# A change to a kernel

A Trainium2 kernel in Tile. Each change is traced through the code before it is run; then its result is given, and at the end why.

## The inputs

From the reference program:

~~~python
D_MODEL = 2048
BATCH = 1
SEQ = 256
DEPTH = 2
CHUNK = 64
Q_BLOCK = 128
HEAD_DIM = 128
N_HEADS = D_MODEL // HEAD_DIM
SB_HEADS = N_HEADS // 2
DIFF_HEADS = N_HEADS - SB_HEADS
SB_DIM = HEAD_DIM
DIFF_QK_DIM = HEAD_DIM // 2
DIFF_V_DIM = HEAD_DIM
ROT_DIM = DIFF_QK_DIM // 4
ROPE_THETA = 500000.0
SB_WIDTH = SB_HEADS * SB_DIM
DIFF_QK_WIDTH = DIFF_HEADS * 2 * DIFF_QK_DIM
DIFF_V_WIDTH = DIFF_HEADS * DIFF_V_DIM
MIX_WIDTH = SB_WIDTH + DIFF_V_WIDTH
IN_WIDTH = 3 * SB_WIDTH + 2 * DIFF_QK_WIDTH + DIFF_V_WIDTH
D_FF = (-(-8 * D_MODEL // 3) + 255) // 256 * 256
EPS = 1e-6
kernel_name = "stickbreak_diffattn_hybrid_encoder"
_drawn_inputs = setup_inputs
def setup_inputs(seed: int = 0) -> dict:
    key = jax.random.key(seed)
    ks = jax.random.split(key, 16)
    f32 = jnp.float32
    def nrm(k, shape, fan_in):
        return jax.random.normal(k, shape, f32) * (fan_in ** -0.5)
    def gain(k, shape):
        return 1.0 + 0.02 * jax.random.normal(k, shape, f32)
    return {
        "x": jax.random.normal(ks[0], (BATCH, SEQ, D_MODEL), f32),
        "w_in": nrm(ks[1], (DEPTH, D_MODEL, IN_WIDTH), D_MODEL),
        "w_o": nrm(ks[2], (DEPTH, MIX_WIDTH, D_MODEL), MIX_WIDTH),
        "sb_out_norm": gain(ks[3], (DEPTH, SB_HEADS, SB_DIM)),
        "diff_subln": gain(ks[4], (DEPTH, DIFF_HEADS, DIFF_V_DIM)),
        "lambda_q1": 0.1 * jax.random.normal(ks[5], (DEPTH, DIFF_QK_DIM), f32),
        "lambda_k1": 0.1 * jax.random.normal(ks[6], (DEPTH, DIFF_QK_DIM), f32),
        "lambda_q2": 0.1 * jax.random.normal(ks[7], (DEPTH, DIFF_QK_DIM), f32),
        "lambda_k2": 0.1 * jax.random.normal(ks[8], (DEPTH, DIFF_QK_DIM), f32),
        "pre_mix_norm": gain(ks[9], (DEPTH, D_MODEL)),
        "post_mix_norm": gain(ks[10], (DEPTH, D_MODEL)),
        "pre_ffn_norm": gain(ks[11], (DEPTH, D_MODEL)),
        "post_ffn_norm": gain(ks[12], (DEPTH, D_MODEL)),
        "w_gate": nrm(ks[13], (DEPTH, D_MODEL, D_FF), D_MODEL),
        "w_up": nrm(ks[14], (DEPTH, D_MODEL, D_FF), D_MODEL),
        "w_down": nrm(ks[15], (DEPTH, D_FF, D_MODEL), D_FF),
    }
def setup_inputs(seed=0):
    import zlib
    import numpy as np
    out = dict(_drawn_inputs(seed))
    spreads = {}
    factors = {'sb_out_norm': 3.381, 'diff_subln': 4.005, 'post_ffn_norm': 3.664}
    for name, (base, spread) in spreads.items():
        noise = np.random.default_rng([zlib.crc32(name.encode()), seed]).standard_normal(out[name].shape)
        drawn = base * np.exp(spread * noise) if base else spread * noise
        out[name] = __import__('jax').numpy.asarray(drawn.astype(out[name].dtype))
    for name, factor in factors.items():
        out[name] = (out[name] * factor).astype(out[name].dtype)
    return out
~~~

## The kernel

This version passes the check below. Parts that the changes do not touch are left out, as marked.

~~~python
import math
from contextlib import ExitStack
import concourse.bass as bass
import concourse.tile as tile
from concourse import mybir
from concourse._compat import with_exitstack
from concourse.masks import make_identity
F32 = mybir.dt.float32
F32R = mybir.dt.float32r
BF16 = mybir.dt.bfloat16
AF = mybir.ActivationFunctionType
ALU = mybir.AluOpType
AX = mybir.AxisListType
PSUM = bass.MemoryType.PSUM
P = 128
D = 2048
S = 256
L = 2
NT = S // P
KT = D // P
NH = 8
FF = 5632
CW = 512
EPS = 1e-6
NEG = -1e30
LOOKAHEAD = 4
PACE = 2
DEFER_ACT = 7
# ... lines 29 to 35 stand in the diff
SEVEN = (2, 4, 5, 6)
FIRST_SEVEN = (4, 6)
FIRST_ORDER = (0, 1, 3, 2, 7, 4, 6, 5)
FORM_AT = {1: 4, 2: 6, 4: 5, 5: 2}
DOWN_SEVEN = (3, 6, 9, 12, 15, 18)
WARM = 13
LEVEL = 232
EARLY = 4
X_BACK = 12
def lambda_init(layer):
    return 0.8 - 0.6 * math.exp(-0.3 * layer)
def weight_order():
    order = []
    def queue_pair(name, l, kp, c):
        order.append((name, l, kp, c))
        return len(order) - 1
    plan = []
    sevens, plain = set(), set()
    for l in range(L):
        lay = {"in": {}, "o": {}, "gate": {}, "up": {}, "down": {}}
        for n, (ca, cb) in enumerate(PAIRS):
            for kp in IN_ORDER if n else range(KT // 2):
                lay["in"][ca, kp] = queue_pair("w_in", l, kp, ca)
                lay["in"][cb, kp] = queue_pair("w_in", l, kp, cb)
                if kp in IN_NOW[l][n]:
                    plain.add(lay["in"][cb, kp])
        order_o = [(c, kp) for kp in KP_O for c in (0, 1)]
        order_o += [(c, kp) for c in (2, 3) for kp in range(KT // 2)]
        lay["order_o"] = order_o
        for c, kp in order_o:
            lay["o"][c, kp] = queue_pair("w_o", l, kp, c)
        for c in range(FF // CW):
            for kp in FIRST_ORDER if c == 0 else range(KT // 2):
                lay["gate"][c, kp] = queue_pair("w_gate", l, kp, c)
                lay["up"][c, kp] = queue_pair("w_up", l, kp, c)
                if kp in (FIRST_SEVEN if c == 0 else SEVEN):
                    sevens.add(lay["up"][c, kp])
        for half in range(2):
            for kp in range(FF // P // 2):
                for c in (2 * half, 2 * half + 1):
                    lay["down"][c, kp] = queue_pair("w_down", l, kp, c)
                if kp in DOWN_SEVEN:
                    sevens.add(lay["down"][2 * half + 1, kp])
        plan.append(lay)
    return order, plan, sevens, plain
def weights_laid_out(inputs):
    import numpy as np
    order = weight_order()[0]
    out = np.empty((len(order), P, 2 * CW), np.float32)
    for o, (name, l, kp, c) in zip(out, order):
        w = inputs[name][l, kp * 2 * P : (kp + 1) * 2 * P, c * CW : (c + 1) * CW]
        o[...] = w.reshape(2, P, CW).transpose(1, 0, 2).reshape(P, 2 * CW)
    return out
# ... lines 89 to 95 stand in the diff
        self.passing = self.more("passing")
        self.sums = self.more("sums")
        self.late = None
    def more(self, what):
        return self.tc.alloc_tile_pool(name=f"{self.name}_{what}", bufs=4, reuse_waits="tile")
    def end_of_sums(self):
        self.sums.release()
        self.sums = None
        self.late = self.more("late")
    def tile(self, *args, **kw):
        for tags, pool in ((self.PASSING, self.passing), (self.SUMS, self.sums), (self.LATE, self.late)):
            if kw["tag"] in tags:
                return pool.tile(*args, **kw)
        return self.lasting.tile(*args, **kw)
    def release(self):
        for pool in (self.late, self.passing, self.lasting):
            pool.release()
@with_exitstack
def kernel_body(
    ctx: ExitStack,
    tc: tile.TileContext,
    x: bass.AP,
    lambda_q1: bass.AP,
    lambda_k1: bass.AP,
    lambda_q2: bass.AP,
    lambda_k2: bass.AP,
    post_mix_norm: bass.AP,
    post_ffn_norm: bass.AP,
    rope: bass.AP,
    x_columns: bass.AP,
    gain_columns: bass.AP,
    weights_in_turn: bass.AP,
    out: bass.AP,
):
    nc = tc.nc
    const = ctx.enter_context(tc.tile_pool(name="const", bufs=1))
    small = ctx.enter_context(tc.tile_pool(name="small", bufs=4))
    wpool = ctx.enter_context(tc.tile_pool(name="wpool", bufs=1))
    ps = ctx.enter_context(tc.tile_pool(name="ps", bufs=1, space=PSUM))
    def acc_bank(name):
        return ps.tile([P, CW], F32, tag="acc", bufs=4, name=name)
    def bank(name):
        return ps.tile([P, CW], F32, tag="b", bufs=3, name=name)
    def last_bank(name):
        return ps.tile([P, CW], F32, tag="o", bufs=1, name=name)
    def four_banks(odd, names):
        makers = (bank, bank, bank, last_bank) if odd else (acc_bank,) * 4
        return [make(n) for make, n in zip(makers, names)]
# ... lines 144 to 148 left out
    def fetch(upto):
        while len(raws) < min(upto, len(stream)):
# ... lines 151 to 162 left out
            raw = wpool.tile([P, 2, CW], F32, tag="raw", bufs=4, name=f"raw{i}")
# ... lines 164 to 166 left out
    def summed(i):
        sums[i] = mix_raw[0].tile([P, 2, CW], F32, tag="T", bufs=mix_raw[2], name=f"T{i}")
        loads.append(nc.sync.dma_start(sums[i], stream[i]))
        nc.gpsimd.dma_start(sums[i][:, 0, :], stream[i - 1][:, 0, :], accum_op=ALU.add)
    mix_pool = [None]
    mix_raw = [None, 0, 0, 0]
    def mixed_weights(i):
        g, u = raws[i - 1], raws[i]
        hi = wpool.tile([P, 2, CW], F32R, tag="hi", bufs=6, name=f"hi{i}")
# ... lines 176 to 181 left out
        if i in plain:
            nc.vector.tensor_tensor(out=u[:, 0, :], in0=g[:, 0, :], in1=u[:, 0, :], op=ALU.add)
        split(hi, lo, u)
        t2 = u[:, 1, :]
        nc.vector.tensor_tensor(out=t2, in0=u[:, 0, :], in1=t2, op=ALU.add)
        nc.vector.tensor_tensor(out=g[:, 0, :], in0=t2, in1=g[:, 0, :], op=ALU.subtract)
        nc.vector.tensor_tensor(out=g[:, 1, :], in0=t2, in1=g[:, 1, :], op=ALU.add)
# ... lines 189 to 193 left out
    def feed(upto):
        fetch(upto)
        while fed[0] < min(upto, len(stream)):
# ... lines 197 to 202 left out
            hi = wpool.tile([P, 2, CW], F32R, tag="hi", bufs=6, name=f"hi{i}")
# ... lines 204 to 224 left out
    def load_x(t, h, src=None):
        cols = slice(h * D // 2, (h + 1) * D // 2)
# ... lines 227 to 241 left out
    spare = bank("spare")
# ... lines 243 to 246 left out
    ident = const.tile([P, P], F32, name="ident")
    make_identity(nc, ident)
# ... lines 249 to 253 left out
    lamsign = const.tile([P, L, 4], F32, name="lamsign")
    def late_constants(pool):
# ... lines 256 to 267 left out
        nc.vector.tensor_copy(ident16, ident)
        nc.gpsimd.memset(hidden, NEG)
# ... lines 270 to 272 left out
        nc.gpsimd.memset(lamsign, 1.0)
        lprod = pool.tile([P, 2, L * 64], F32, tag="t2", name="lprod")
        lsum = pool.tile([P, 2, L], F32, tag="t2", name="lsum")
        for i in range(2):
            nc.vector.tensor_tensor(out=lprod[:, i, :], in0=lams[:, 2 * i, :], in1=lams[:, 2 * i + 1, :], op=ALU.mult)
            nc.vector.tensor_reduce(
                out=lsum[:, i, :], in_=lprod[:, i, :].rearrange("p (l d) -> p l d", l=L), axis=AX.X, op=ALU.add
            )
        nc.scalar.activation(lsum, lsum, AF.Exp)
        for l in range(L):
            c0 = 80 + l * NH
            nc.vector.tensor_scalar_mul(gains[:, c0 : c0 + NH], gains[:, c0 : c0 + NH], 1.0 - lambda_init(l))
            for q in range(2):
                col = lamsign[:, l, 2 * q + 1 : 2 * q + 2]
# ... lines 287 to 290 left out
    nc.gpsimd.memset(eps, EPS)
    def rsqrt(dst, src, inv, nm):
        n = dst.shape[-1]
        m = small.tile([P, 2, 4], F32, tag="rsq", bufs=4, name=f"rsq_{nm}")
        u, ms = m[:, 0, 0:n], m[:, 1, 0:n]
        nc.scalar.activation(u, src, AF.Ln, scale=inv, bias=eps)
        nc.scalar.activation(dst, u, AF.Exp, scale=-0.5)
        nc.vector.tensor_scalar(out=ms, in0=src, scalar1=inv, scalar2=EPS, op0=ALU.mult, op1=ALU.add)
        nc.vector.tensor_tensor(out=u, in0=dst, in1=dst, op=ALU.mult)
        nc.vector.tensor_tensor(out=u, in0=u, in1=ms, op=ALU.mult)
        nc.vector.tensor_scalar(out=u, in0=u, scalar1=-0.5, scalar2=1.5, op0=ALU.mult, op1=ALU.add)
        nc.vector.tensor_tensor(out=dst, in0=dst, in1=u, op=ALU.mult)
    def transposed(t, g0, tiles, cols=range(4)):
        for cg in cols:
            pb = bank(f"xT_ps{t}_{cg}")
            for j in range(4):
                k = cg * 4 + j
                nc.tensor.transpose(pb[:, j * P : (j + 1) * P], x_part(t, k * P, P), ident)
            for j in range(4):
                k = cg * 4 + j
                rounded = nc.scalar.activation(
                    tiles[k][:, 0, t * P : (t + 1) * P], pb[:, j * P : (j + 1) * P], AF.Copy, scale=gains[:, g0 + k : g0 + k + 1]
                )
            for j in range(4):
                k = cg * 4 + j
                rest = nc.vector.scalar_tensor_tensor(
                    out=tiles[k][:, 1, t * P : (t + 1) * P],
                    in0=pb[:, j * P : (j + 1) * P],
                    scalar=gains[:, g0 + k : g0 + k + 1],
                    in1=tiles[k][:, 0, t * P : (t + 1) * P].bitcast(F32),
                    op0=ALU.mult,
                    op1=ALU.subtract,
                )
        return rounded, rest
    def x_tiles(nm):
        return [x_pool[0].tile([P, 2, S], F32R, tag="xT", bufs=KT, name=f"{nm}_{k}") for k in range(KT)]
    def inv_rms(t, pool, nm, parts=None):
        ss = small.tile([P, 1], F32, tag="ssx", name=f"ssx_{nm}_{t}")
        part = small.tile([P, 4], F32, tag="ssp", name=f"ssp_{nm}_{t}")
        for h in range(4):
            if parts is None:
                junk = pool.tile([P, CW], F32, tag="t2", name=f"junk_{nm}_{t}_{h}")
                nc.scalar.activation(junk, x_part(t, h * CW, CW), AF.Square, accum_out=part[:, h : h + 1])
            else:
                nc.scalar.activation(parts[h], parts[h], AF.Square, accum_out=part[:, h : h + 1])
        nc.vector.tensor_reduce(out=ss, in_=part, axis=AX.X, op=ALU.add)
        rs = small.tile([P, 3], F32, tag="rs", bufs=4, name=f"rs_{nm}_{t}")
        rsqrt(rs[:, 0:1], ss, 1.0 / D, f"{nm}_{t}")
# ... lines 339 to 345 stand in the diff
    def start(gen, n=1):
        running.append([clock[0] + n, gen])
# ... lines 348 to 356 stand in the diff
                except StopIteration:
                    running.remove(e)
    def run_until(done):
        while not done():
            tick()
    def unit(accs, stat, i, kp, toks, first, last, ahead=LOOKAHEAD):
        hi, lo = weights(i, ahead)
        for kk in range(2):
            tick()
            k = 2 * kp + kk
            for t in toks:
                st = stat[k]
                sh, sl = st[:, 0, t * P : (t + 1) * P], st[:, 1, t * P : (t + 1) * P]
                a = accs[t]
                nc.tensor.matmul(a, sh, hi[:, kk, :], start=first and kk == 0, stop=False)
                nc.tensor.matmul(a, sh, lo[:, kk, :], start=False, stop=False)
                nc.tensor.matmul(a, sl, hi[:, kk, :], start=False, stop=last and kk == 1)
    def evac_chunk(pool, acc, mg, ssm, gpost, c, t, nm):
        junk = pool.tile([P, CW], F32, tag="t2", name=f"jm_{nm}_{t}_{c}")
        nc.scalar.activation(junk, acc, AF.Square, accum_out=ssm[t][:, c : c + 1])
        if c % 2 == 0:
            mg[t, c // 2] = pool.tile([P, 2, CW], F32, tag="qk", bufs=4, name=f"mg_{nm}_{t}_{c}")
        m = mg[t, c // 2][:, c % 2, :]
        nc.vector.tensor_tensor(out=m, in0=acc, in1=gpost[:, c * CW : (c + 1) * CW], op=ALU.mult)
    def evac_sum(pool, acc, mg, ssm, gpost, c, t, nm):
        m = mg[t, c // 2][:, c % 2, :]
        nc.vector.tensor_tensor(out=m, in0=acc, in1=m, op=ALU.add)
        junk = pool.tile([P, CW], F32, tag="t2", name=f"jm_{nm}_{t}_{c}")
        nc.scalar.activation(junk, m, AF.Square, accum_out=ssm[t][:, c : c + 1])
        nc.vector.tensor_tensor(out=m, in0=m, in1=gpost[:, c * CW : (c + 1) * CW], op=ALU.mult)
    def rescale(mg, ssm, t, nm, then=None):
        tot = small.tile([P, 2], F32, tag="tot", name=f"tot_{nm}_{t}")
        nc.vector.tensor_reduce(out=tot[:, 0:1], in_=ssm[t], axis=AX.X, op=ALU.add)
        rsqrt(tot[:, 1:2], tot[:, 0:1], 1.0 / D, f"{nm}_{t}_p")
        for c in range(4):
            sl = x_part(t, c * CW, CW)
            nc.vector.scalar_tensor_tensor(
                out=sl, in0=mg[t, c // 2][:, c % 2, :], scalar=tot[:, 1:2], in1=sl, op0=ALU.mult, op1=ALU.add
            )
            if then is not None:
                then(t, c)
    def store(t, c):
        cols = slice(c * CW, (c + 1) * CW)
        nc.sync.dma_start(ov[t][:, cols], x_part(t, c * CW, CW))
    def norm_pair(pool, ob, mix, mixed, h0, gcol, nm):
        ss = small.tile([P, 4], F32, tag="oss", name=f"oss_{nm}")
        for i in range(4):
            junk = pool.tile([P, CW], F32, tag="t2", name=f"jo_{nm}_{i}")
            nc.scalar.activation(junk[:, 0:P], ob[:, i * P : (i + 1) * P], AF.Square, accum_out=ss[:, i : i + 1])
        yield
        rs = small.tile([P, 4], F32, tag="ors", name=f"ors_{nm}")
        rsqrt(rs, ss, 1.0 / P, nm)
        on = pool.tile([P, 4, P], F32, tag="t2", name=f"on_{nm}")
        nc.vector.tensor_tensor(
            out=on, in0=ob.rearrange("p (i d) -> p i d", i=4), in1=rs.unsqueeze(2).to_broadcast([P, 4, P]), op=ALU.mult
        )
        yield
        yield
        while not clear(2):
            yield 1
        for j in range(2):
            mix[h0 + j] = pool.tile([P, 2, S], F32R, tag="mix" + nm[0], bufs=NH, name=f"mix_{nm}_{j}")
        pb = bank(f"oT_ps_{nm}")
        for i in range(4):
            nc.tensor.transpose(pb[:, i * P : (i + 1) * P], on[:, i, :], ident)
        for j in range(2):
            nc.scalar.activation(
                mix[h0 + j][:, 0, :], pb[:, j * S : (j + 1) * S], AF.Copy, scale=gains[:, gcol + j : gcol + j + 1]
            )
            nc.vector.scalar_tensor_tensor(
                out=mix[h0 + j][:, 1, :],
                in0=pb[:, j * S : (j + 1) * S],
                scalar=gains[:, gcol + j : gcol + j + 1],
                in1=mix[h0 + j][:, 0, :].bitcast(F32),
                op0=ALU.mult,
                op1=ALU.subtract,
            )
            mixed.add(h0 + j)
    def attend(pool, kind, l, g, st, mix, mixed):
        for hp in range(2):
            while (hp, 1) not in st["w"] or "v" not in st or not clear(4):
                yield 1
            nm = f"{kind}{l}_{g}_{hp}"
            ob = ps.tile([P, CW], F32, tag="o", bufs=1, name=f"o_{nm}")
            v = st["v"]
            for j in range(2):
                cols = slice((2 * hp + j) * P, (2 * hp + j + 1) * P)
                w = st["w"][hp, j]
                o0 = ob[:, j * S : j * S + P]
                o1 = ob[:, j * S + P : (j + 1) * S]
                nc.tensor.matmul(o0, w[0], v[:, 0, cols], start=True, stop=True)
                nc.tensor.matmul(o1, w[1], v[:, 0, cols], start=True, stop=False)
                nc.tensor.matmul(o1, w[2], v[:, 1, cols], start=False, stop=True)
            yield
            h0 = g * 4 + 2 * hp
            g0 = (64 if kind == "sb" else 80) + l * NH + h0
            yield from norm_pair(pool, ob, mix, mixed, h0 + (0 if kind == "sb" else NH), g0, nm)
    def stick_weights(pool, l, g, st):
        q, k = st["q"], st["k"]
        for hp in range(2):
            nm = f"sb{l}_{g}_{hp}"
            while claims[0] or not clear(10):
                yield 1
            claims[0] += 1
            za, zb = bank(f"za_{nm}"), bank(f"zb_{nm}")
            za3 = za.rearrange("p (h q) -> p h q", h=2)
            zb3 = zb[:, 0:S].rearrange("p (h q) -> p h q", h=2)
            for j in range(2):
                h = 2 * hp + j
                nc.tensor.matmul(
                    za3[:, j, :], k[:, h, 0:P], q[:, h, :], start=j == 0, stop=False, skip_group_check=True
                )
                nc.tensor.matmul(
                    zb3[:, j, :], k[:, h, P:S], q[:, h, P:S], start=j == 0, stop=False, skip_group_check=True
                )
            mask = hidden.unsqueeze(1).to_broadcast([P, 2, P])
            nc.tensor.matmul(za3[:, :, 0:P], ident16, mask, start=False, stop=False, skip_group_check=True)
            nc.tensor.matmul(zb3, ident16, mask, start=False, stop=False, skip_group_check=True)
            a = pool.tile([P, 2 * (S + P)], F32, tag="a", bufs=2, name=f"a_{nm}")
            parts = ((za, a[:, 0 : 2 * S]), (zb[:, 0:S], a[:, 2 * S : 2 * S + S]))
            for z, a_ in parts:
                nc.scalar.activation(a_, z, AF.Abs)
            nc.scalar.activation(a, a, AF.Exp, scale=-1.0)
            yield
            nc.scalar.activation(a, a, AF.Ln, bias=1.0)
            for z, a_ in parts:
                nc.vector.scalar_tensor_tensor(out=a_, in0=z, scalar=0.0, in1=a_, op0=ALU.max, op1=ALU.add)
            yield
            ah = pool.tile([P, 2 * (S + P)], F32R, tag="ah", bufs=1, name=f"ah_{nm}")
            nc.scalar.activation(ah, a, AF.Copy)
            al = pool.tile([P, 2 * (S + P)], F32R, tag="al", bufs=1, name=f"al_{nm}")
            nc.vector.tensor_tensor(out=al, in0=a, in1=ah.bitcast(F32), op=ALU.subtract)
            yield
            yield
            for i, p in enumerate((ah, al)):
                pa, pb = p[:, 0 : 2 * S], p[:, 2 * S : 2 * S + S]
                nc.tensor.matmul(za, negtri, pa, start=False, stop=False, skip_group_check=True)
                nc.tensor.matmul(
# ... lines 495 to 501 stand in the diff
            claims[0] -= 1
            yield
            for j in range(2):
                st["w"][hp, j] = (
                    w[:, j * S : j * S + P],
# ... lines 507 to 585 stand in the diff
        rb = pool.tile([P, NH, 16], F32, tag="rb", bufs=1, name=f"rb_{nm}")
        def table(a, b):
            return rope_sb[:, t, a:b].unsqueeze(1).to_broadcast([P, NH, b - a])
        eng = nc.gpsimd
        eng.tensor_tensor(out=ra, in0=v16, in1=table(0, 16), op=ALU.mult)
        eng.tensor_tensor(out=rb[:, :, 0:8], in0=v16[:, :, 8:16], in1=table(16, 24), op=ALU.mult)
        eng.tensor_tensor(out=rb[:, :, 8:16], in0=v16[:, :, 0:8], in1=table(24, 32), op=ALU.mult)
        eng.tensor_tensor(out=v16, in0=ra, in1=rb, op=ALU.add)
    def opening(pool, accs, xT, stats, sums_of, settle):
        xr = []
        def load():
            kp = len(xr)
            xr.append(pool.tile([P, 2, S], F32, tag="tok", name=f"xr{kp}"))
            nc.sync.dma_start(xr[kp], x_columns[:, 2 * kp : 2 * kp + 2, :])
        def split(k):
            g, src = gains[:, k : k + 1], xr[k // 2][:, k % 2, :]
            nc.scalar.activation(xT[k][:, 0, :], src, AF.Copy, scale=g)
            nc.vector.scalar_tensor_tensor(
                out=xT[k][:, 1, :], in0=src, scalar=g, in1=xT[k][:, 0, :].bitcast(F32), op0=ALU.mult, op1=ALU.subtract
            )
        load()
        both = []
        for i in range(2):
            both.append((
                wpool.tile([P, 2, CW], F32, tag="raw", bufs=4, name=f"raw{i}"),
                wpool.tile([P, 2, CW], F32R, tag="hi", bufs=6, name=f"hi{i}"),
                wpool.tile([P, 2, CW], F32R, tag="lo", bufs=6, name=f"lo{i}"),
            ))
            raws.append(both[i][0])
        for kk in range(2):
            for i in range(2):
                loads.append(nc.sync.dma_start(raws[i][:, kk, :], stream[i][:, kk, :]))
        load()
        fetch(4)
        for kk in range(2):
            split(kk)
            for raw, hi, lo in both:
                nc.scalar.activation(hi[:, kk, :], raw[:, kk, :], AF.Copy)
                nc.vector.tensor_tensor(out=lo[:, kk, :], in0=raw[:, kk, :], in1=hi[:, kk, :].bitcast(F32), op=ALU.subtract)
        for i in range(2):
            ready[i] = both[i][1:]
        fed[0] = 2
        for kp in range(KT // 2):
            if kp:
                split(2 * kp)
                split(2 * kp + 1)
            if kp + 2 < KT // 2:
                load()
                fetch(2 * kp + 6)
            for part in ((0,), (1,)) if kp == KT // 2 - 1 else (range(NT),):
                eight_in(accs, xT, 0, PAIRS[0], kp, part, kp == 0, kp == KT // 2 - 1, 0)
# ... lines 637 to 640 left out
            if kp >= 4 and kp - 4 < len(IN_SEVEN):
                sums_of(IN_SEVEN[kp - 4])
    def first_stats(pool, rs):
        parts = []
        for t in range(NT):
            for h in range(0, 4, 2):
                for j in (h, h + 1):
                    parts.append(pool.tile([P, CW], F32, tag="mixd", bufs=NH, name=f"x0_{t}_{j}"))
                    nc.sync.dma_start(parts[-1], xv[t][:, j * CW : (j + 1) * CW])
                if t == 1 and h == 2:
                    late_constants(pool)
                    rs += [inv_rms(u, pool, "in0", parts[4 * u : 4 * u + 4]) for u in range(NT)]
                    scales(rs)
                yield
    def scales(rs):
        for t in range(NT):
            nc.vector.tensor_scalar_mul(rs[t][:, 1:2], rs[t][:, 0:1], 1.0 / math.sqrt(P))
            nc.vector.tensor_scalar_mul(rs[t][:, 2:3], rs[t][:, 0:1], 1.0 / 8.0)
    def eight_in(accs, xT, l, cc, kp, toks, first, last, ahead=LOOKAHEAD):
        ws = [weights(plan[l]["in"][c, kp], ahead) for c in cc]
        for kk in range(2):
            for t in toks:
                tick()
                st = xT[2 * kp + kk]
                stat = (st[:, 0, t * P : (t + 1) * P], st[:, 1, t * P : (t + 1) * P])
                for col, (hi, lo) in enumerate(ws):
                    product(accs[2 * t + col], stat, (hi[:, kk, :], lo[:, kk, :]), first and kk == 0, last and kk == 1)
    def pair_forms(pool, spool, bufs, tiles, kp, nm):
        f = pool.tile([P, 2, S], F32, tag="t2", name=f"f{nm}_{kp}")
        for kk in range(2):
            st = tiles[2 * kp + kk]
            nc.vector.tensor_tensor(out=f[:, kk, :], in0=st[:, 0, :].bitcast(F32), in1=st[:, 1, :].bitcast(F32), op=ALU.add)
        return token_sums(pool, spool, bufs, f[:, 0, 0:P], f[:, 1, 0:P], f[:, 0, P:S], f[:, 1, P:S], f"{nm}_{kp}")
    def mixer_in(pool, l, rs, xT, mix, mixed):
        heads = {}
        forms = {}
        mix_pool[0] = pool.sums
        def sums_of(kp):
            forms[kp] = pair_forms(pool, pool.sums, len(IN_SEVEN), xT, kp, f"in{l}")
        for n, cc in enumerate(PAIRS):
            banks = [acc_bank(f"in{l}_{c}_{t}") for t in range(NT) for c in cc]
            mine = IN_NOW[l][n]
            w, toks = None, {}
            def settle(t):
                with tc.high_priority(offset=URGENT):
                    for col, c in enumerate(cc):
                        kind, g = divmod(c, 2)
                        src = banks[2 * t + col]
# ... lines 689 to 695 stand in the diff
                            nc.scalar.activation(st["half"][:, t, :], src, AF.Copy, scale=rs[t][:, 0:1])
                            if t == 1:
                                st["v"] = st["half"]
                            continue
                        by = {0: 1, 1: 0, 3: 2, 4: 0}[kind]
                        tok = pool.tile([P, CW], F32, tag="tok", name=f"tok{l}_{c}_{t}")
                        nc.scalar.activation(tok, src, AF.Copy, scale=rs[t][:, by : by + 1])
                        if kind in (3, 4):
                            rotate(pool, tok, t, f"{l}_{c}_{t}")
                        toks[c, t] = tok
            def flip(c, toks):
# ... lines 707 to 713 stand in the diff
                for t in range(NT):
                    while not clear(2):
                        yield 1
                    pb = bank(f"qkT_ps{l}_{c}_{t}")
                    for j in range(4):
                        nc.tensor.transpose(pb[:, j * P : (j + 1) * P], toks[c, t][:, j * P : (j + 1) * P], ident)
                    nc.vector.tensor_copy(tT[:, :, t * P : (t + 1) * P], pb.rearrange("p (h q) -> p h q", h=4))
                    yield 1
                st[key + "done"] = True
                if "qdone" in st and "kdone" in st:
                    if kind < 3:
# ... lines 725 to 731 stand in the diff
            else:
                kps = IN_ORDER if n else tuple(range(KT // 2))
                extra = None
                burst[0] = clock[0] + 4 * kps.index(mine[0]) if mine and n else None
                for j, kp in enumerate(kps):
                    first, last = j == 0, j == len(kps) - 1
                    if n == 0 and 2 <= j < 2 + len(IN_SEVEN):
                        sums_of(IN_SEVEN[j - 2])
                    if kp in mine:
# ... lines 741 to 750 stand in the diff
                                burst[0] = clock[0] + 4 * (len(kps) - 1 - j) + 4 * IN_ORDER.index(IN_NOW[l][n + 1][0])
                            else:
                                pool.end_of_sums()
                        continue
                    if n == 0 and j < 2:
                        if j == 0:
                            for t in range(NT):
                                for kp in kps[:2]:
                                    eight_in(banks, xT, l, cc, kp, (t,), kp == kps[0], False)
                        continue
                    if first or last:
                        for t in range(NT):
                            eight_in(banks, xT, l, cc, kp, (t,), first, last)
                            if last:
                                settle(t)
                    else:
                        eight_in(banks, xT, l, cc, kp, range(NT), first, last)
                    if j == 0 and n == len(PAIRS) - 1:
                        xs[:] = [[pool.tile([P, D // 2], F32, tag="x", bufs=4, name=f"x{l}_{t}_{h}") for h in range(2)] for t in range(NT)]
                        with in_turn():
                            for t, h in ((0, 0), (0, 1), (1, 0), (1, 1)):
                                load_x(t, h, away[-1] if l else None)
            wait = 3
            for c in cc:
                if c // 2 not in (2, 5):
                    start(flip(c, toks), wait if c // 2 < 3 else wait + 6)
                    wait += 2
    def seven_in(banks, extra, sums, xT, l, cc, kp, first, last):
        hi, lo = weights(plan[l]["in"][cc[0], kp], LOOKAHEAD)
        m = weights(plan[l]["in"][cc[1], kp], LOOKAHEAD)
        seven_products(banks, extra, sums, *pair_blocks(xT, kp), hi, lo, m, first, last)
    def pair_blocks(tiles, kp):
        e, o = tiles[2 * kp], tiles[2 * kp + 1]
        return (e[:, 0, 0:P], e[:, 1, 0:P]), (o[:, 0, 0:P], o[:, 1, 0:P]), (o[:, 0, P:S], o[:, 1, P:S])
    def load_gain(pool, v, nm, gp=None):
        if gp is None:
            gp = pool.tile([P, D], F32, tag="gpost", bufs=1, name=f"gpost_{nm}")
        with in_turn():
            nc.sync.dma_start(gp, v.partition_broadcast(P))
        return gp
    def product(a, stat, moving, first, last):
        sh, sl = stat
        hi, lo = moving
        nc.tensor.matmul(a, sh, hi, start=first, stop=False)
        nc.tensor.matmul(a, sh, lo, start=False, stop=False)
        nc.tensor.matmul(a, sl, hi, start=False, stop=last)
    def token_sums(pool, spool, bufs, a11, a12, a21, a22, nm):
        s = pool.tile([P, 4, P], F32, tag="t2", name=f"s{nm}")
# ... lines 799 to 801 left out
        nc.vector.tensor_tensor(out=s[:, 3, :], in0=s[:, 1, :], in1=a12, op=ALU.add)
# ... lines 803 to 823 left out
    def shared_part(extra, w):
        p1, p6, p7, q5 = extra
        nc.scalar.copy(w[0], p1)
        nc.vector.tensor_tensor(out=w[1], in0=p6, in1=w[0], op=ALU.add)
        nc.vector.tensor_tensor(out=w[2], in0=p7, in1=w[1], op=ALU.add)
# ... lines 829 to 831 left out
    for l in range(L):
# ... lines 833 to 842 left out
        ssm = [small.tile([P, 4], F32, tag="ssm", name=f"ssm_o{l}_{t}") for t in range(NT)]
# ... lines 844 to 882 left out
        def pair_sums(kp):
            f = pool.tile([P, 2, S], F32, tag="t2", name=f"f{l}_{kp}")
            for kk in range(2):
                st = xT[2 * kp + kk]
                nc.vector.tensor_tensor(out=f[:, kk, :], in0=st[:, 0, :].bitcast(F32), in1=st[:, 1, :].bitcast(F32), op=ALU.add)
            forms[kp] = token_sums(pool, gu, len(SEVEN), f[:, 0, 0:P], f[:, 1, 0:P], f[:, 0, P:S], f[:, 1, P:S], f"{l}_{kp}")
        def eight(banks, c, kp, toks, first, last):
            g, u = weights(plan[l]["gate"][c, kp], LOOKAHEAD), weights(plan[l]["up"][c, kp], LOOKAHEAD)
            for kk in range(2):
                st = xT[2 * kp + kk]
                for t in toks:
                    tick()
                    stat = (st[:, 0, t * P : (t + 1) * P], st[:, 1, t * P : (t + 1) * P])
# ... lines 896 to 903 left out
        for c in range(FF // CW):
            banks = four_banks(c % 2, [f"c{q}_{l}_{c}" for q in ("11", "12", "21", "22")])
            mine = FIRST_SEVEN if c == 0 else SEVEN
            order = FIRST_ORDER if c == 0 else tuple(range(KT // 2))
# ... lines 908 to 928 left out
            for t, u in ((0, w[1]), (1, w[3])):
                nc.vector.tensor_tensor(out=sg[t], in0=banks[2 * t], in1=sg[t], op=ALU.add)
                nc.scalar.activation(sg[t], sg[t], AF.Silu, scale=rs[t][:, 0:1])
                nc.vector.tensor_tensor(out=u, in0=banks[2 * t + 1], in1=u, op=ALU.add)
                nc.vector.scalar_tensor_tensor(out=sg[t], in0=u, scalar=rs[t][:, 0:1], in1=sg[t], op0=ALU.mult, op1=ALU.mult)
            def flip(sg=sg, at=at, c=c):
                for t in range(NT):
                    pb = (bank if c % 2 else acc_bank)(f"actT_ps{l}_{c}_{t}")
                    for j in range(4):
                        nc.tensor.transpose(pb[:, j * P : (j + 1) * P], sg[t][:, j * P : (j + 1) * P], ident)
                    nc.scalar.copy(at[:, :, t * P : (t + 1) * P], pb.rearrange("p (k q) -> p k q", k=4))
                    yield 1
# ... lines 941 to 948 left out
        ssm = [small.tile([P, 4], F32, tag="ssm", name=f"ssm_d{l}_{t}") for t in range(NT)]
        nkp = FF // P // 2
        for half in range(2):
# ... lines 952 to 983 left out
            def down_seven(kp):
# ... lines 985 to 987 left out
                a11, a12, a22 = ((jh[:, kk, cols], jl[:, kk, cols]) for kk, cols in ((0, slice(0, P)), (1, slice(0, P)), (1, slice(P, S))))
# ... lines 989 to 1053 left out
def _rope_table():
# ... lines 1055 to 1058 left out
    return np.concatenate([cos, cos, -sin, sin], axis=1).astype(np.float32)
def kernel(**inputs):
# ... lines 1061 to 1070 left out
    for name, a in feeds:
        arrays[f"in_{name}_dram"] = a
        args.append(nc.dram_tensor(f"in_{name}_dram", a.shape, _mybir.dt.from_np(a.dtype), kind="ExternalInput").ap())
    for i, (shape, dtype) in enumerate(_OUTS):
        dt = _mybir.dt.from_np(_np.dtype(dtype))
        args.append(nc.dram_tensor(f"out_{i}_dram", shape, dt, kind="ExternalOutput").ap())
# ... lines 1077 to 1079 left out
    got = tuple(r.results[0][f"out_{i}_dram"] for i in range(len(_OUTS)))
    return got[0]
~~~

## The check

Each version is built for the chip and then run in the instruction-level simulator with its race detector on. The run must end, and the outputs must be finite and agree with the reference within bounds. A version can fail by a data race, a semaphore race, a deadlock, NaN or inf, wrong values, a read of memory that it has not written, or a refusal by the build. The simulator fills memory that was never written with NaN and refuses most reads of bytes that still belong to an earlier tile. Tile gives a tile its slot at its first write; tiles of one tag take their slots in the order in which the code first writes them, while other ready work may be reordered; a deadlock over slots is found when the kernel is built. The race detector takes semaphore waits and drains, with what follows from them, as order. Queue order serves between TensorE's matmuls and transposes, except in the row-tile case below; on another engine it does not order a compute instruction's write after an earlier compute instruction's read, whatever the distance. It also counts as data races, when nothing orders them, two engines on one PSUM bank and 32-partition quadrant, reads included; two matmuls from different row tiles of one tiling mode into one bank and quadrant; and two Pool instructions in which different Q7 cores both read or both write the same 16 partitions, the cores being counted from each operand's start partition. A wait on an engine's compute instruction covers its earlier compute instructions. Most reads of SBUF or PSUM bytes last written under another tensor's name are refused, padding included.

## Change 1, to the kernel above

~~~diff
--- before.py
+++ after.py
@@ -29,7 +29,7 @@
 URGENT = 50
 TAIL = 3
 KP_O = (4, 5, 6, 7, 0, 1, 2, 3)
-PAIRS = ((6, 8), (10, 7), (9, 11), (0, 2), (4, 1), (3, 5))
+PAIRS = ((6, 8), (10, 7), (9, 0), (11, 2), (1, 3), (4, 5))
 IN_SEVEN = (4, 5, 6)
 IN_ORDER = (0, 1, 4, 5, 6, 2, 3, 7)
 IN_NOW = (((), IN_SEVEN, IN_SEVEN, IN_SEVEN, IN_SEVEN, ()), (IN_SEVEN, IN_SEVEN, IN_SEVEN, IN_SEVEN, IN_SEVEN, ()))
@@ -89,7 +89,7 @@
 class Rooms:
     PASSING = ("a", "ah", "al", "w", "v", "ra", "rb")
     SUMS = ("Th", "Tl", "sh", "sl")
-    LATE = ("mixs", "x")
+    LATE = ("mixs", "x", "w_late")
     def __init__(self, tc, name):
         self.tc, self.name = tc, name
         self.lasting = self.more("lasting")
@@ -339,7 +339,7 @@
         return rs
     clock = [0]
     running = []
-    burst = [None, False]
+    burst = [None]
     claims = [0]
     def clear(n):
         return burst[0] is None or clock[0] + n <= burst[0]
@@ -348,9 +348,7 @@
     def tick():
         clock[0] += 1
         for e in list(running):
-            if burst[1]:
-                e[0] += 1
-            elif e[0] <= clock[0]:
+            if e[0] <= clock[0]:
                 try:
                     n = next(e[1])
                     e[0] = clock[0] + (PACE if n is None else n)
@@ -495,7 +493,8 @@
                     za3[:, :, P:S], negone, pb.rearrange("p (h q) -> p h q", h=2), start=False, stop=i == 1, skip_group_check=True
                 )
                 nc.tensor.matmul(zb[:, 0:S], negtri, pb, start=False, stop=i == 1, skip_group_check=True)
-            w = pool.tile([P, 2 * (S + P)], F32, tag="w", bufs=3, name=f"w_{nm}")
+            tag = "w_late" if (g, hp) == (1, 1) else "w"
+            w = pool.tile([P, 2 * (S + P)], F32, tag=tag, bufs=1 if tag != "w" else 3, name=f"w_{nm}")
             nc.scalar.activation(w[:, 0 : 2 * S], za, AF.Exp)
             nc.scalar.activation(w[:, 2 * S : 2 * S + S], zb[:, 0:S], AF.Exp)
             yield
@@ -507,79 +506,80 @@
                     w[:, j * S + P : (j + 1) * S],
                     w[:, 2 * S + j * P : 2 * S + (j + 1) * P],
                 )
-    def diff_weights(pool, l, g, st):
+    def diff_weights(pool, l, g, st, j):
         q, k = st["q"], st["k"]
         for hp in range(2):
-            w = pool.tile([P, 2 * (S + P)], F32, tag="w", bufs=3, name=f"pT_{l}_{g}_{hp}")
-            for j in range(2):
-                h = 2 * hp + j
-                nm = f"df{l}_{g}_{h}"
-                while claims[0] or not clear(4):
-                    yield 1
-                claims[0] += 1
-                sc = [bank(f"s{m}_{nm}") for m in range(2)]
+            h = 2 * hp + j
+            nm = f"df{l}_{g}_{h}"
+            while claims[0] or not clear(4):
+                yield 1
+            claims[0] += 1
+            sc = [bank(f"s{m}_{nm}") for m in range(2)]
+            for qt in range(2):
+                for m in range(2):
+                    r = slice(m * 64, (m + 1) * 64)
+                    nc.tensor.matmul(
+                        sc[m][:, qt * P : qt * P + (qt + 1) * P],
+                        q[r, h, qt * P : (qt + 1) * P],
+                        k[r, h, 0 : (qt + 1) * P],
+                        start=True,
+                        stop=True,
+                    )
+            mx = small.tile([P, 4], F32, tag="mx", name=f"mx_{nm}")
+            for m in range(2):
+                blk = sc[m][0:64, 0 : S + S].rearrange("p (b c) -> p b c", c=64)[:, 1:6:4, :]
+                nc.vector.memset(blk, NEG)
                 for qt in range(2):
-                    for m in range(2):
-                        r = slice(m * 64, (m + 1) * 64)
-                        nc.tensor.matmul(
-                            sc[m][:, qt * P : qt * P + (qt + 1) * P],
-                            q[r, h, qt * P : (qt + 1) * P],
-                            k[r, h, 0 : (qt + 1) * P],
-                            start=True,
-                            stop=True,
-                        )
-                mx = small.tile([P, 4], F32, tag="mx", name=f"mx_{nm}")
-                for m in range(2):
-                    blk = sc[m][0:64, 0 : S + S].rearrange("p (b c) -> p b c", c=64)[:, 1:6:4, :]
-                    nc.vector.memset(blk, NEG)
-                    for qt in range(2):
-                        nc.vector.tensor_reduce(
-                            out=mx[:, 2 * qt + m : 2 * qt + m + 1],
-                            in_=sc[m][:, qt * P : qt * P + (qt + 1) * P],
-                            axis=AX.X,
-                            op=ALU.max,
-                            negate=True,
-                        )
-                yield
-                e = pool.tile([P, 2, S + P], F32, tag="a", bufs=2, name=f"e_{nm}")
-                sm = small.tile([P, 4], F32, tag="sm", name=f"sm_{nm}")
-                for m in range(2):
-                    for qt in range(2):
-                        c = 2 * qt + m
-                        nc.scalar.activation(
-                            e[:, m, qt * P : qt * P + (qt + 1) * P],
-                            sc[m][:, qt * P : qt * P + (qt + 1) * P],
-                            AF.Exp,
-                            bias=mx[:, c : c + 1],
-                            accum_out=sm[:, c : c + 1],
-                        )
-                yield
-                claims[0] -= 1
-                nc.vector.reciprocal(sm, sm)
-                nc.vector.tensor_tensor(out=sm, in0=sm, in1=lamsign[:, l, :], op=ALU.mult)
+                    nc.vector.tensor_reduce(
+                        out=mx[:, 2 * qt + m : 2 * qt + m + 1],
+                        in_=sc[m][:, qt * P : qt * P + (qt + 1) * P],
+                        axis=AX.X,
+                        op=ALU.max,
+                        negate=True,
+                    )
+            yield
+            e = pool.tile([P, 2, S + P], F32, tag="a", bufs=2, name=f"e_{nm}")
+            sm = small.tile([P, 4], F32, tag="sm", name=f"sm_{nm}")
+            for m in range(2):
                 for qt in range(2):
-                    cs = slice(qt * P, qt * P + (qt + 1) * P)
-                    nc.vector.tensor_scalar_mul(e[:, 0, cs], e[:, 0, cs], sm[:, 2 * qt : 2 * qt + 1])
-                    nc.vector.scalar_tensor_tensor(
-                        out=e[:, 0, cs],
-                        in0=e[:, 1, cs],
-                        scalar=sm[:, 2 * qt + 1 : 2 * qt + 2],
-                        in1=e[:, 0, cs],
-                        op0=ALU.mult,
-                        op1=ALU.add,
+                    c = 2 * qt + m
+                    nc.scalar.activation(
+                        e[:, m, qt * P : qt * P + (qt + 1) * P],
+                        sc[m][:, qt * P : qt * P + (qt + 1) * P],
+                        AF.Exp,
+                        bias=mx[:, c : c + 1],
+                        accum_out=sm[:, c : c + 1],
                     )
-                yield
-                yield
-                while not clear(2):
-                    yield 1
-                tp = bank(f"pT_{nm}")
-                for b in range(3):
-                    nc.tensor.transpose(tp[:, b * P : (b + 1) * P], e[:, 0, b * P : (b + 1) * P], ident)
-                wj = w[:, j * (S + P) : (j + 1) * (S + P)]
-                nc.vector.tensor_copy(wj, tp[:, 0 : S + P])
+            yield
+            claims[0] -= 1
+            nc.vector.reciprocal(sm, sm)
+            nc.vector.tensor_tensor(out=sm, in0=sm, in1=lamsign[:, l, :], op=ALU.mult)
+            for qt in range(2):
+                cs = slice(qt * P, qt * P + (qt + 1) * P)
+                nc.vector.tensor_scalar_mul(e[:, 0, cs], e[:, 0, cs], sm[:, 2 * qt : 2 * qt + 1])
+                nc.vector.scalar_tensor_tensor(
+                    out=e[:, 0, cs],
+                    in0=e[:, 1, cs],
+                    scalar=sm[:, 2 * qt + 1 : 2 * qt + 2],
+                    in1=e[:, 0, cs],
+                    op0=ALU.mult,
+                    op1=ALU.add,
+                )
+            yield
+            yield
+            while not clear(2):
                 yield 1
-                st["w"][hp, j] = tuple(wj[:, b * P : (b + 1) * P] for b in range(3))
-        st["scored"] = True
+            tp = bank(f"pT_{nm}")
+            for b in range(3):
+                nc.tensor.transpose(tp[:, b * P : (b + 1) * P], e[:, 0, b * P : (b + 1) * P], ident)
+            if hp not in st["pT"]:
+                st["pT"][hp] = pool.tile([P, 2 * (S + P)], F32, tag="w", bufs=3, name=f"pT_{l}_{g}_{hp}")
+            w = st["pT"][hp]
+            wj = w[:, j * (S + P) : (j + 1) * (S + P)]
+            nc.vector.tensor_copy(wj, tp[:, 0 : S + P])
+            yield 1
+            st["w"][hp, j] = tuple(wj[:, b * P : (b + 1) * P] for b in range(3))
+        st["scored"] += 1
     def rotate(pool, tok, t, nm):
         v16 = tok.rearrange("p (h d) -> p h d", d=64)[:, :, 0:16]
         ra = pool.tile([P, NH, 16], F32, tag="ra", bufs=1, name=f"ra_{nm}")
@@ -689,7 +689,7 @@
                         if w is not None:
                             src = w[:, 2 * t + col, :]
                             nc.vector.tensor_tensor(out=src, in0=banks[2 * t + col], in1=src, op=ALU.add)
-                        st = heads.setdefault((kind // 3, g), {"w": {}})
+                        st = heads.setdefault((kind // 3, g), {"w": {}, "pT": {}, "scored": 0})
                         if kind in (2, 5):
                             if t == 0:
                                 st["half"] = pool.tile([P, NT, CW], F32, tag="v", bufs=2, name=f"v{l}_{c}")
@@ -707,7 +707,7 @@
                 kind, g = divmod(c, 2)
                 st = heads[kind // 3, g]
                 before = {(0, 0): (1, 0), (0, 1): (1, 1)}.get((kind // 3, g))
-                while before and "scored" not in heads[before]:
+                while before and heads[before]["scored"] < 2:
                     yield 1
                 key = "q" if kind in (0, 3) else "k"
                 tT = st[key] = pool.tile([P, 4, S], F32, tag="qk", bufs=4, name=f"{key}T{l}_{c}")
@@ -725,7 +725,8 @@
                         start(stick_weights(pool, l, g, st))
                         start(attend(pool, "sb", l, g, st, mix, mixed))
                     else:
-                        start(diff_weights(pool, l, g, st))
+                        for j in range(2):
+                            start(diff_weights(pool, l, g, st, j), 1 + 3 * j)
                         start(attend(pool, "df", l, g, st, mix, mixed))
             if n == 0 and l == 0:
                 opening(pool, banks, xT, first_stats(pool, rs), sums_of, settle)
@@ -741,10 +742,9 @@
                         if extra is None:
                             assert claims[0] == 0
                             extra = four_banks(True, [f"{q}_in{l}_{n}" for q in ("p1", "p6", "p7", "q5")])
-                            burst[1] = True
                         seven_in(banks, extra, forms[kp], xT, l, cc, kp, kp == mine[0], kp == mine[-1])
                         if kp == mine[-1]:
-                            burst[:] = None, False
+                            burst[0] = None
                             w = pool.tile([P, 4, CW], F32, tag="gpost", bufs=1, name=f"w{l}_{n}")
                             shared_part(extra, [w[:, i, :] for i in range(4)])
                             if n + 1 < len(PAIRS) and IN_NOW[l][n + 1]:
~~~

### Trace

1. The hunks in order:
   - `PAIRS`: which column chunks share banks and weight pairs in each mixer pass.
   - `Rooms.LATE`: gains tag `"w_late"`.
   - `burst`, `tick`: the freeze flag `burst[1]` goes, so generators run during a burst.
   - `stick_weights`: the `w` of (g, hp) = (1, 1) moves to `w_late`, one slot of 2*(256+128)*4 = 3072 bytes.
   - `diff_weights`: one generator per `j`; `pT` is made at the copy (tag `w`, 3 slots) and kept in `st["pT"]`; tags `a`, `b`, `mx`, `sm` are touched.
   - `settle`, `flip`: `scored` becomes a count.
   - Two `start` calls, at +1 and +4.
   - Burst end: only `burst[0]` is cleared.

2. New pairs: (6,8), (10,7), (9,0), (11,2), (1,3), (4,5). Each of 0..11 appears once. `weight_order` queues by `PAIRS` and `plan` is looked up by chunk, so host layout and kernel move together. `plain` uses `cb` in passes n, and `seven_in` takes `cc[1]`, the same chunk. Pass 5 has empty `IN_NOW` and takes the plain path. `settle` treats each column by its own kind, so 9 may be mixed with 0. The indices close.

3. Does `w_late` exist before its first request? `tile` would call `.tile` on `None` if `late` were unset. Stick g=1 needs chunks 1 and 3, both of pass 4, whose flips start after that pass. `pool.end_of_sums()` runs at `kp == mine[-1]` of pass 4, because `IN_NOW[l][5]` is empty in both layers, so it comes earlier in the same pass. The pool exists. Its growth is 3072 bytes on top of `x` (4 x 4096) and `mixs`; the sums it replaces are partly in lines left out, so no total can be formed.

4. Without the freeze, can a generator take a `b` or `o` bank while `extra` holds all four? `burst[0]` is clock + 4*2 at a pass start, since `IN_ORDER.index(4)` is 2 and each `kp` ticks four times; at the end of a burst in a pass that goes by `IN_ORDER` it is clock + 12 + 8, the same point. `clear(n)` is false once clock + n exceeds it, so no new bank is asked for inside.
   - Stick: claims at c with `clear(10)`, last reads z at c+8, drops the claim at c+10, no later than the burst tick.
   - Diff: claims with `clear(4)`, Exp at c+2, drops at c+4.
   - Attend: `ob` at c, last read (`on`) at c+4, under `clear(4)`.
   
   The tick at clock = burst runs before the assertion, so `claims[0] == 0` holds. In the burst itself the generators emit no instruction. It closes.

5. Can attend meet a missing key? It waits only for `(hp, 1)` but reads `st["w"][hp, j]` for both j. This was safe when j was sequential. Now j=0 starts three ticks before j=1, and the two stand next to each other in `running`, j=0 first.
   - First trip: j=0 claims at c and drops at c+4; j=1 polls at c+3, fails, and claims at c+4 after j=0 in the same tick. j=0 transposes at c+8 and sets (0,0) at c+9; j=1 at c+12 and c+13.
   - Second trip: j=0 claims at c+9, ahead of j=1 at c+13.
   - Blocked trip: both poll `clear(2)` every tick; the tick it opens, j=0 passes first, and next tick sets its key first.
   - A foreign claimant cannot stand between adjacent entries, so whenever the claim frees, j=0 polls before j=1.
   
   Key (hp,0) is always set first.

6. Tag `a` has two slots, and two `e` tiles now overlap. Can a third be first-written ahead of the transposes that free the first? Claims are at least 4 apart: `e` i is written at c+2 and read out at c+8; `e` i+2 is written no earlier than c+10. If `clear(2)` blocks at c+8, `clear(4)` is false too, so no third claim comes. When the gate opens, a stick earlier in the list may claim first and write `a` in that tick: it waits on slot `a`, its za and zb hold two `b` banks, and the third `b` bank serves the transposes that free an `e`. No further claim comes before that one drops. No cycle follows.

7. Two pT banks in one tick beside two score banks make four requests on three `b` slots. Each pT frees on its own copy, needing only its `w` slot; the scores need only Vector maxima and an `a` slot. It closes given step 6.

8. Tag `w`, three slots: pT df0 x2, pT df1 x2, sb0 x2, sb1 hp0. Stick's v chunks 4 and 5 arrive only at the end of pass 5, so three stick `w` tiles fill the tag and the fourth goes to `w_late`. The df tiles must be gone first: v10 and v11 settle in passes 1 and 3, and df attends need only their weights (`(hp, 1)` in `st["w"]`), `o`, a clear window and v. After pass 4's burst, `burst[0]` is `None`, so df1's attend goes on while the sticks run. pT takes its slot at its first write, which is also its order in the tag.

9. `qk` has four slots: 6, 8, 7, then 9 and 0. After pass 2, chunk 0's flip starts at +5 and 9's at +9. If 0 passes first, `scored` of df0 is 2, so every reader of 6 and 8 has been emitted and 9 can take a slot. If 0 is held, 9 takes the fourth slot and 0 follows later. Chunk 2 also waits for df0; 1 and 3 wait for df1, which frees 7 and 9. The count reaches 2 only after both generators finish.

10. `tok` at its four default slots: `settle` writes 4, 2, 4, 2, 4, 0 tiles in the passes. Chunk 2's flip starts at +3 of pass 4, before its burst at +8, so its toks go before pass 4 settles. `v`, two slots: 10, 11, 4, 5; df attends have over 40 ticks after pass 4's burst before pass 5 settles.

11. Races: the halves `w[:, j*384:(j+1)*384]` are disjoint, and attend's matmuls depend on both copies through Tile. Score matmuls of rows 0–63 and 64–127 write separate banks `sc[0]` and `sc[1]`; between two TensorE writes the Trainium skill names a collision only for different row tiles in one bank and quadrant. PSUM reads stay on Vector and Scalar.

12. Weighing: no fault is established. The riskiest access is attend's read of `st["w"][hp, 0]` after testing only `(hp, 1)`, closed by the order of the adjacent `start` calls; next comes bank use near a burst, closed by `clear`. The remaining doubt is the 3072 bytes of `w_late` and the unseen lines. The forecast is a pass.

Verdict before the run: it passes the check (chance of passing: 77 in 100).

### Result

The version deadlocked.

~~~text
DeadlockException: Deadlock detected!
Tile o_sb0_1_0_2949 (needed by I-2950, InstMatmult from kernel.py::445) is waiting for a slot of tag 'o' of pool 'ps' (bufs=1); all of that tag's slots are held by o_sb0_0_0_2942.
Tile hi110_3279 (needed by I-3280, InstActivation from kernel.py::204) is waiting for a slot of tag 'hi' of pool 'wpool' (bufs=6); all of that tag's slots are held by hi104_3073, hi105_3127, hi106_3163, hi107_3203, hi108_3221, hi109_3261.
Tile raw114_3349 (needed by I-3350, InstDMACopy from kernel.py::164) is waiting for a slot of tag 'raw' of pool 'wpool' (bufs=4); all of that tag's slots are held by raw110_3277, raw111_3295, raw112_3313, raw113_3331.
If the tiles on a line above must be live at the same time, raise bufs= for their tag or give some of them another tag.
  line 1077, in kernel: with _tile.TileContext(nc) as tc:
~~~

## Trying a fix

The message has `o_sb0_1_0` (I-2950, first matmul of `attend`) waiting while `o_sb0_0_0` holds the single `o` slot. The new `PAIRS` ends in (4, 5), so both stick v chunks settle in one pass and both attends pass their test in one tick; 2942 to 2949 leaves room for just six matmuls between. Two ticks later group 0 emits four `t2` junks, then group 1 its four. Group 0's `on` comes after those in tag `t2`. Group 1's junks need its bank, which needs group 0's `on` to finish reading. That is a cycle; `hi110` and `raw114` are likely starved behind it. Formerly 4 and 5 stood in different pairs. A repair must keep a second `o` request out until `on` is emitted. A separate claim does that for every attend, and keeps the new pairs.

~~~diff
--- before.py
+++ after.py
@@ -341,5 +341,5 @@
     running = []
     burst = [None]
-    claims = [0]
+    claims = [0, 0]
     def clear(n):
         return burst[0] is None or clock[0] + n <= burst[0]
@@ -409,4 +409,5 @@
             out=on, in0=ob.rearrange("p (i d) -> p i d", i=4), in1=rs.unsqueeze(2).to_broadcast([P, 4, P]), op=ALU.mult
         )
+        claims[1] -= 1
         yield
         yield
@@ -433,6 +434,7 @@
     def attend(pool, kind, l, g, st, mix, mixed):
         for hp in range(2):
-            while (hp, 1) not in st["w"] or "v" not in st or not clear(4):
+            while (hp, 1) not in st["w"] or "v" not in st or claims[1] or not clear(4):
                 yield 1
+            claims[1] += 1
             nm = f"{kind}{l}_{g}_{hp}"
             ob = ps.tile([P, CW], F32, tag="o", bufs=1, name=f"o_{nm}")
~~~

The claim taken at c falls at c+4, once `on` stands in the code, so the next bank's matmuls and junks follow every use of the old bank. `clear(4)` still puts the drop no later than the burst tick, before `extra` takes `o`. No tile is added. One `on` may hold a `t2` slot beside the other group's junks, leaving three. The risk is a fault hidden later, in layer 1 or the output projection, which rests partly on unprinted lines. A pass is likely. Chance of passing: 77 in 100.

The patched version passed the check.

The run confirms that the patched version builds and passes the whole check; it was not run on a chip. The patch cures the fault for the check and keeps all of the change, the new `PAIRS` included. A second attend that becomes ready in the same tick emits its matmuls four or more ticks later, while the transposes after `on` may still interleave. The sentence that begins "A repair must keep a second `o` request out" is too strong: by the same reading, a tag of its own for `on` would also break the cycle, though that was not run, and the printed lines do not show whether there is room for it. The shares of `t2` and of tag `o` in the stall were not tested apart.

## Why change 1 failed

By the rule stated with the check, tiles of one tag are first written in the order in which the code writes them, so a ready tile cannot overtake one that waits. Before the change, `PAIRS` ended in `(4, 1), (3, 5)`: chunk 4 settled a pass before chunk 5, and group 1's weights could begin only after chunk 3, which also settled in the last pass. That timing kept the two stick attends apart. No claim guarded tag `o`, since `claims[0]` guards only the scores.

On a chip. The build stops while the instructions are being ordered, so no program exists and nothing reaches a chip.

The trace in hindsight. Step 4 is right about bursts but stopped short. It followed one attend, "`ob` at c, last read (`on`) at c+4", and tested it only against a burst's `extra` banks, never against another attend. Step 8 held the needed facts: chunks 4 and 5 arrive only at the end of pass 5, and the three stick `w` tiles, sb1 hp0 among them, exist by then. It counted slots of `w` and stopped, though this means that both attends wait on the same event.

The printed `settle` showed the rest: for t == 1, `st["v"] = st["half"]` runs for both columns inside one call. Listing the `t2` tiles of two interleaved `norm_pair` calls would have closed the cycle. The false step is step 12: its forecast of a pass rested on that gap, and neither of the doubts it kept, the 3072 bytes of `w_late` and the unseen lines, was this fault.

To carry over. When a reordering makes two generators wait on values set at one moment, write out their interleaved emissions: where one generator's tile holds the last slot of its tag and a reader still to come writes a tile of a shared tag, the build deadlocks if the other generator's tiles of that shared tag come first and themselves need the held slot.
